# A change to a kernel

A Trainium2 kernel in Tile for eight cores. Each change is traced through the code before it is run; then its result is given, and at the end why.

## The inputs

From the reference program:

~~~python
D_MODEL = 1024
BATCH = 1
SEQ = 512
DEPTH = 1
GRID_W = 64
CTX_LEN = 256
N_MIXERS = 2
EPS = 1e-6
GLA_HEADS = 4
GLA_KDIM = D_MODEL // 2
GLA_VDIM = D_MODEL
GLA_KHEAD = GLA_KDIM // GLA_HEADS
GLA_VHEAD = GLA_VDIM // GLA_HEADS
GLA_GATE_RANK = 16
GLA_GATE_NORM = 16.0
GLA_CHUNK = 64
POOL_WINDOWS = (2, 4, 8, 16)
POOL_GROUP = D_MODEL // len(POOL_WINDOWS)
N_EXPERTS = 16
N_EXPERT_GROUPS = 4
EXPERTS_PER_GROUP = N_EXPERTS // N_EXPERT_GROUPS
TOP_K = 2
D_EXPERT = D_MODEL // 2
kernel_name = 'hybrid_gla_pool_moe_prefix_dit'
_drawn_inputs = setup_float32
def setup_float32(seed: int = 0) -> dict:
    key = jax.random.key(0)
    ks = jax.random.split(key, 24)
    n_gla = len(range(0, DEPTH, N_MIXERS))
    n_pool = len(range(1, DEPTH, N_MIXERS))
    f32 = jnp.float32
    def nrm(k, shape, fan):
        return jax.random.normal(k, shape, f32) * (fan ** -0.5)
    def rnd(k, shape, s):
        return jax.random.normal(k, shape, f32) * s
    return {
        'x': rnd(ks[0], (BATCH, SEQ, D_MODEL), 1.0),
        'c': rnd(ks[1], (BATCH, D_MODEL), 1.0),
        'ctx': rnd(ks[2], (BATCH, CTX_LEN, D_MODEL), 1.0),
        'c_ctx': rnd(ks[3], (D_MODEL,), 1.0),
        'norm1_g': 1.0 + rnd(ks[4], (DEPTH, D_MODEL), 0.02),
        'norm2_g': 1.0 + rnd(ks[5], (DEPTH, D_MODEL), 0.02),
        'w_mod': 0.5 * nrm(ks[6], (DEPTH, D_MODEL, 6 * D_MODEL), D_MODEL),
        'b_mod': rnd(ks[7], (DEPTH, 6 * D_MODEL), 0.02),
        'gla_w_in': nrm(ks[8], (n_gla, D_MODEL, 2 * GLA_KDIM + 2 * GLA_VDIM), D_MODEL),
        'gla_w_gate_a': nrm(ks[9], (n_gla, 2, D_MODEL, GLA_GATE_RANK), D_MODEL),
        'gla_w_gate_b': nrm(ks[10], (n_gla, 2, GLA_GATE_RANK, GLA_KDIM), GLA_GATE_RANK),
        'gla_b_gate': rnd(ks[11], (n_gla, 2, GLA_KDIM), 0.1),
        'gla_norm_g': 1.0 + rnd(ks[12], (n_gla, GLA_VHEAD), 0.02),
        'gla_w_out': nrm(ks[13], (n_gla, GLA_VDIM, D_MODEL), GLA_VDIM),
        'pool_w': nrm(ks[14], (n_pool, len(POOL_WINDOWS), POOL_GROUP, POOL_GROUP), POOL_GROUP),
        'pool_b': rnd(ks[15], (n_pool, len(POOL_WINDOWS), POOL_GROUP), 0.02),
        'pool_scale': 1.0 + rnd(ks[16], (n_pool, D_MODEL), 0.1),
        'w_router': nrm(ks[17], (D_MODEL, N_EXPERTS), D_MODEL),
        'b_router': rnd(ks[18], (N_EXPERTS,), 0.01),
        'w_gate_e': nrm(ks[19], (DEPTH, N_EXPERTS, D_MODEL, D_EXPERT), D_MODEL),
        'w_up_e': nrm(ks[20], (DEPTH, N_EXPERTS, D_MODEL, D_EXPERT), D_MODEL),
        'w_down_e': nrm(ks[21], (DEPTH, N_EXPERTS, D_EXPERT, D_MODEL), D_EXPERT),
        'final_g': 1.0 + rnd(ks[22], (D_MODEL,), 0.02),
    }
def setup_float32(seed=0):
    import zlib
    import numpy as np
    out = dict(_drawn_inputs(seed))
    spreads = {}
    factors = {'c_ctx': 2.894,
     'norm1_g': 3.648,
     'gla_b_gate': 3.54,
     'gla_norm_g': 18.005,
     'final_g': 7.833,
     'norm2_g': 8.0,
     'b_router': 6.634}
    for name, (base, spread) in spreads.items():
        noise = np.random.default_rng([zlib.crc32(name.encode()), seed]).standard_normal(out[name].shape)
        drawn = base * np.exp(spread * noise) if base else spread * noise
        out[name] = jnp.asarray(drawn.astype(out[name].dtype))
    for name, factor in factors.items():
        out[name] = (out[name] * factor).astype(out[name].dtype)
    return out
def setup_inputs():
    return {k: jnp.asarray(v).astype(jnp.bfloat16) for k, v in setup_float32(0).items()}
~~~

## The kernel

This version passes the check below. Parts that the changes do not touch are left out, as marked.

~~~python
import contextlib
import ml_dtypes
import numpy as np
import concourse.bass as bass
from concourse import mybir
F32 = mybir.dt.float32
BF = mybir.dt.bfloat16
U8 = mybir.dt.uint8
I32 = mybir.dt.int32
AF = mybir.ActivationFunctionType
OP = mybir.AluOpType
AX = mybir.AxisListType
ET = mybir.EngineType
GROUPS = [list(range(8))]
EPS = 1e-6
W8 = ("core_a", "core_b", "hbm")
def input_shard_spec():
    return {"w_mod": (None, W8, None), "c": (None, W8), "c_ctx": (W8,)}
def kernel(tc, ins, outs):
    nc = tc.nc
    V, A, P, T, S = nc.vector, nc.scalar, nc.gpsimd, nc.tensor, nc.sync
    out = outs[0]
    with contextlib.ExitStack() as stack:
# ... lines 24 to 29 left out
        def st(shape, dt, name, tag=None):
            return cur[0].tile(shape, dt, name=name, tag=tag or name)
        def et(shape, dt, name, tag=None):
            return early.tile(shape, dt, name=name, tag=tag or name)
        def bank(dt=F32):
            return ps.tile([128, 512] if dt == F32 else [128, 1024], dt, name="bank", tag="bank")
        def block(*outs_):
            cc = blocks.enter_context(
                tc.collective(replica_groups=GROUPS, shared_outs=list(outs_), sems=len(outs_))
            )
            sems = list(cc.sems)
            def send(dst, src, kw):
                r = sems.pop(0)
                n = cc.remote_dma_broadcast_einops(dst, src, remote_sem=r, **kw)
                return lambda: cc.wait_inc(r, n, acquire=[dst])
            return send
        def exchange(*moves):
            send = block(*[m[0] for m in moves])
            for w in [send(*m) for m in moves]:
                w()
            blocks.close()
        blocks = contextlib.ExitStack()
        AG = dict(repeat="R p f -> S p R f")
        A2A = dict(rearrange="R p S f -> S p R f")
        vc = st([128, 2], BF, "vc")
        S.dma_start(out=vc[:, 0:1], in_=ins["c"][0, :].rearrange("(p o) -> p o", o=1))
        A.dma_start(out=vc[:, 1:2], in_=ins["c_ctx"][:].rearrange("(p o) -> p o", o=1))
        wm = et([128, 6144], BF, "wm")
        S.dma_start(out=wm[:, 0:2048], in_=ins["w_mod"][0, :, 0:2048])
        edram = nc.inline_tensor(np.eye(128, dtype=np.float32), name="keye")
        idf_t = st([128, 128], F32, "idf")
        A.dma_start(out=idf_t[:], in_=edram[:, :])
        idf = idf_t[:]
        vb = st([64, 128], BF, "vb")
        A.preload_act_table_set("natural_log_exp_and_others")
        A.dma_start(out=vb[0:48, :], in_=ins["b_mod"][0, :].rearrange("(k p) -> k p", p=128))
        A.dma_start(out=vb[48:56, :], in_=ins["norm1_g"][0, :].rearrange("(k p) -> k p", p=128))
        A.dma_start(out=vb[56:64, :], in_=ins["norm2_g"][0, :].rearrange("(k p) -> k p", p=128))
        xt = et([128, 6, 1024], BF, "xt")
        S.dma_start(out=xt[:, 2:4, :], in_=ins["x"][0, 0:256, :].rearrange("(t p) d -> p t d", p=128))
        S.dma_start(out=xt[:, 4:6, :], in_=ins["x"][0, 256:512, :].rearrange("(t p) d -> p t d", p=128))
        wcat = et([128, 8, 416], BF, "wcat")
        win = ins["gla_w_in"][0]
        for z in range(2):
            S.dma_start(
                out=wcat[:, :, 16 * z : 16 * z + 16],
                in_=ins["gla_w_gate_a"][0, z].rearrange("(k p) c -> p k c", p=128),
            )
        pid = S.partition_id()
        hd = pid // 2
        half = pid % 2
        onesf_t = st([128, 128], F32, "onesf")
        P.memset(onesf_t[:], 1.0)
# ... lines 83 to 90 left out
        def warm(n):
            p = bank()
            for _ in range(n):
                T.matmul(p[:], lhsT=wz[:, 0:128], rhs=wz[:], start=True, stop=True)
        def rsq(o, i, n, scale):
            tmp = st(list(i.shape), F32, n)
            A.activation(tmp[:], i, AF.Ln, bias=epsb[0 : i.shape[0], :], scale=scale)
            A.activation(o, tmp[:], AF.Exp, scale=-0.5)
# ... lines 99 to 105 left out
        sc = st([128, 2, 2], BF, "sc")
# ... lines 107 to 127 left out
        def xtrans(t):
            pt = bank(dt=BF)
            for k in range(8):
                T.transpose(pt[:, 128 * k : 128 * k + 128], xt[:, t, 128 * k : 128 * k + 128], idb[:])
            return pt
        def xevac(t, pt, e=None):
            o, i = xT[:, :, 128 * t : 128 * t + 128], pt[:].rearrange("p (k c) -> p k c", k=8)
            if e is A:
                A.copy(o, i)
            else:
                V.tensor_copy(o, i)
        def xsq(t):
            A.activation(junk[:], xt[:, t, :], AF.Square, accum_out=ssq[:, t : t + 1])
# ... lines 141 to 160 left out
        S.dma_start(out=gatew[:], in_=mine1[0:1, 0:1])
        S.dma_start(out=wcat[:, :, 32:160], in_=win[:, bass.ds(hd * 128 + 512, 128)].rearrange("(k p) c -> p k c", p=128))
        S.dma_start(out=xt[:, 0:2, :], in_=ins["ctx"][0].rearrange("(t p) d -> p t d", p=128))
        S.dma_start(out=wcat[:, :, 288:416], in_=win[:, bass.ds(hd * 128, 128)].rearrange("(k p) c -> p k c", p=128))
        S.dma_start(out=wcat[:, :, 160:288], in_=win[:, bass.ds(pid * 128 + 1024, 128)].rearrange("(k p) c -> p k c", p=128))
        wgb = st([64, 128], BF, "wgb")
# ... lines 167 to 173 left out
        S.dma_start(out=vb2[0:2, :], in_=ins["gla_b_gate"][0, :, bass.ds(hd * 128, 128)])
        S.dma_start(out=vb2[2:4, :], in_=ins["gla_norm_g"][0].rearrange("(k p) -> k p", p=128))
# ... lines 176 to 180 left out
        S.dma_start(out=selb[:], in_=sbd[:, :])
# ... lines 182 to 184 left out
        S.dma_start(out=msk[:], in_=mdram[:, :].rearrange("p (a b) -> p a b", a=2))
        wr = st([128, 8, 1024], BF, "wr")
        S.dma_start(out=wr[:], in_=win[:, 2048:3072].rearrange("(k p) c -> p k c", p=128))
        S.dma_start(out=wm[:, 2048:6144], in_=ins["w_mod"][0, :, 2048:6144])
        wo = st([128, 8, 1024], BF, "wo")
        S.dma_start(out=wo[:], in_=ins["gla_w_out"][0].rearrange("(k p) c -> p k c", p=128))
        wrt = st([128, 8, 16], BF, "wrt")
        S.dma_start(out=wrt[:], in_=ins["w_router"].rearrange("(k p) c -> p k c", p=128))
        brt = st([64, 16], BF, "brt")
        S.dma_start(out=brt[:], in_=ins["b_router"][:].partition_broadcast(64))
        dc = np.zeros((8, 64, 400), np.float32)
        dc[:, :, 0:64] = np.triu(np.ones((64, 64)), 1)
# ... lines 197 to 201 left out
        dcb = st([64, 400], BF, "dcb")
        S.dma_start(out=dcb[:], in_=ddram[bass.ds(pid, 1)].rearrange("o a b -> (o a) b"))
        tdram = nc.inline_tensor(np.tile((-4.8e-7 * np.arange(16)).astype(np.float32), (64, 1)), name="ktie")
        tie = st([64, 16], F32, "tie")
        S.dma_start(out=tie[:], in_=tdram[:, :])
        brp = st([64, 16], F32, "brp")
        P.tensor_tensor(brp[:], brt[:], tie[:], OP.add)
        fgr = st([128, 128], BF, "fgr")
        S.dma_start(out=fgr[:], in_=ins["final_g"][bass.ds(pid * 128, 128)].partition_broadcast(128))
        w1 = st([128, 4, 8, 256], BF, "w1")
        w3 = st([128, 4, 8, 256], BF, "w3")
        for g in range(4):
            for w, nm in ((w1, "w_gate_e"), (w3, "w_up_e")):
                S.dma_start(
                    out=w[:, g],
                    in_=ins[nm][0, bass.ds(hd + 4 * g, 1), :, bass.ds(half * 256, 256)].rearrange(
                        "o (k p) c -> p (o k) c", p=128
                    ),
                )
        w2 = st([128, 4, 2, 1024], BF, "w2")
        for g in range(4):
            S.dma_start(
                out=w2[:, g],
                in_=ins["w_down_e"][0, bass.ds(hd + 4 * g, 1), bass.ds(half * 256, 256), :].rearrange(
                    "o (k p) c -> p (o k) c", p=128
                ),
            )
        rsq(rst[:, 2:6], ssq[:, 2:6], "rq0", 1.0 / 1024)
        red1 = st([128, 2, 8, 2], F32, "red1")
        V.tensor_reduce(
            red1[:].rearrange("p j k v -> p (j k v)"), every1[:].rearrange("p r f -> p f r"), axis=AX.X, op=OP.add
        )
        ma = st([128, 8, 2], F32, "ma")
        V.scalar_tensor_tensor(
            ma[:], red1[:, 1], 1.0, vbt[:, 48:56].unsqueeze(2).to_broadcast([128, 8, 2]), op0=OP.add, op1=OP.mult
        )
        sh = red1[:, 0]
        gw = [et([128, 8, 2, 2, 16], BF, f"gw{s}") for s in range(2)]
        for s in range(2):
            gt_ = et([128, 8, 32], F32, f"gt{s}")
            g4 = gt_[:].rearrange("p k (z r) -> p k z r", z=2)
            hv = (slice(0, 4), slice(4, 8)) if s == 0 else (slice(0, 8),)
            for v in hv:
                V.tensor_tensor(gt_[:, v], wcat[:, v, 0:32], ma[:, v, s : s + 1].to_broadcast([128, v.stop - v.start, 32]), OP.mult)
            for v in hv:
                V.tensor_copy(gw[s][:, v, :, 0, :], g4[:, v])
# ... lines 248 to 251 left out
        V.tensor_tensor(shb[:, :, :, 1], sh, shb[:, :, :, 0], OP.subtract)
        gz = et([128, 8, 2, 2, 16], BF, "gz")
        P.memset(gz[:], 0.0)
        P.tensor_copy(gz[:, :, :, 0, :], wcat[:, :, 0:32].rearrange("p k (z r) -> p k z r", z=2))
        rbc = et([128, 768], F32, "rbc")
        rhl = st([128, 2, 6], BF, "rhl")
        def rsplit(a, b):
            V.tensor_copy(rhl[:, 0, a:b], rst[:, a:b])
            V.tensor_tensor(rhl[:, 1, a:b], rst[:, a:b], rhl[:, 0, a:b], OP.subtract)
        plo, prb = {}, {}
        def zlow(s, t0, n):
            p = plo.get(s) or bank()
            for k in range(8):
                T.matmul(
                    p[0:64, 0:n],
                    lhsT=gw[s][:, k].rearrange("p z h r -> p (z h r)"),
                    rhs=xT[:, k, t0 : t0 + n],
                    start=(k == 0),
                    stop=(k == 7),
                )
            plo[s] = p
# ... lines 273 to 286 left out
        wl = [et([128, 8, 384], BF, "wll"), et([128, 8, 256], BF, "wlc")]
        def modhi(s, a, b, ks=range(8)):
            for k in ks:
                A.activation(wh[s][:, k, a:b], wcat[:, k, 32 + a : 32 + b], AF.Copy, scale=ma[:, k, s : s + 1])
        def modlo(s, a, b, k0=0, k1=8):
            for k in range(k0, k1):
                V.scalar_tensor_tensor(
                    wl[s][:, k, a:b],
                    wcat[:, k, 32 + a : 32 + b],
                    ma[:, k, s : s + 1],
                    wh[s][:, k, a:b],
                    op0=OP.mult,
                    op1=OP.subtract,
                )
        def proj_T(cols, s, t0, n, p=None, ks=range(8)):
            p = p or bank()
            for k in ks:
                for i, w in enumerate((wh[s], wl[s])):
                    T.matmul(
                        p[:, 0:n],
                        lhsT=w[:, k, cols : cols + 128],
                        rhs=xT[:, k, t0 : t0 + n],
                        start=(k == 0 and i == 0),
                        stop=(k == 7 and i == 1),
                    )
            return p
        LAT, CTX = (0, 256, 512), (1, 0, 256)
        zlow(*LAT)
        modhi(0, 0, 128)
        rsplit(2, 6)
        modlo(0, 0, 128)
        rbm(*LAT)
        A.copy(rbc[:, 256:768], prb[0][:])
        pb = bank()
        for k in range(8):
# ... lines 322 to 330 left out
        blo = st([64, 2], F32, "blo")
        bl2 = blt[:].rearrange("p (v h) -> p v h", h=2)
        V.tensor_tensor(blo[:], bl2[:, :, 0], bl2[:, :, 1], OP.add)
        ptc = [xtrans(0), xtrans(1)]
        xsq(0)
        xsq(1)
        rsq(rst[:, 0:2], ssq[:, 0:2], "rq1", 1.0 / 1024)
        P.tensor_tensor(wh[1][:], wcat[:, :, 32:288], ma[:, :, 1:2].to_broadcast([128, 8, 256]), OP.mult)
        prb[1], plo[1], pk_lat = bank(), bank(), bank()
        proj_T(0, *LAT, p=pk_lat, ks=range(0, 4))
        low = et([64, 768], F32, "low")
        lT = et([64, 2, 768], BF, "lT")
        def low1(s, t0, n):
            a, b = t0, t0 + n
            V.tensor_tensor(low[:, a:b], plo[s][0:64, 0:n], rbc[0:64, a:b], OP.mult)
        def low2(s, t0, n):
            a, b = t0, t0 + n
            A.activation(lT[:, 0, a:b], low[:, a:b], AF.Identity, bias=blo[:, s : s + 1])
        def low3(s, t0, n):
            a, b = t0, t0 + n
            V.scalar_tensor_tensor(
                lT[:, 1, a:b], low[:, a:b], blo[:, s : s + 1], lT[:, 0, a:b], op0=OP.add, op1=OP.subtract
            )
        low1(*LAT)
        low2(*LAT)
        xevac(0, ptc[0])
        xevac(1, ptc[1])
        low3(*LAT)
        rsplit(0, 2)
        rbm(*CTX)
        zlow(*CTX)
        modhi(0, 128, 384, range(0, 4))
        modlo(0, 128, 384, 0, 4)
        A.copy(rbc[:, 0:256], prb[1][:, 0:256])
        modhi(0, 128, 384, range(4, 8))
        low1(*CTX)
        modlo(0, 128, 384, 4, 8)
        low2(*CTX)
        low3(*CTX)
        proj_T(0, *LAT, p=pk_lat, ks=range(4, 8))
        pv2 = bank(dt=BF)
        T.transpose(pv2[:, 0:4], vb2[:], idb[0:4, 0:4])
        vbt2 = st([128, 4], F32, "vbt2")
        V.tensor_copy(vbt2[:], pv2[:, 0:4])
        nbg = st([128, 2], F32, "nbg")
        V.tensor_scalar(nbg[:], vbt2[:, 0:2], -1.0, None, op0=OP.mult)
        pzs = []
        for a, b, os_ in ((256, 768, (256, 0)), (0, 256, (0, 512))):
            for d in range(2):
                n = b - a
                pz = bank()
                for i in range(2):
                    T.matmul(
                        pz[:, 0:n],
                        lhsT=wgb[32 * d : 32 * d + 32, :],
                        rhs=lT[32 * d : 32 * d + 32, i, a:b],
                        start=(i == 0),
                        stop=(i == 1),
                    )
                pzs.append((d, os_[d], n, pz))
        pb2 = bank()
        for i, a in enumerate((32, 288)):
            for k in range(8):
                T.matmul(
                    pb2[:, 4 * i : 4 * i + 4],
                    lhsT=wcat[:, k, a : a + 128],
                    rhs=shb[:, k].rearrange("p a b -> p (a b)"),
                    start=(k == 0),
                    stop=(k == 7),
                )
        for k in range(8):
            T.matmul(
                pb2[0:4, 128:256],
                lhsT=shb[:, k].rearrange("p a b -> p (a b)"),
                rhs=wcat[:, k, 160:288],
                start=(k == 0),
                stop=(k == 7),
            )
        gx = et([128, 4, 768], F32, "gx", "xt")
        sp = [gx[:, d] for d in range(2)]
        mz = [gx[:, 2 + d] for d in range(2)]
        def logsig(d):
            for d_, o, n, pz in pzs:
                if d_ == d:
                    A.activation(sp[d][:, o : o + n], pz[:, 0:n], AF.Abs, bias=vbt2[:, d : d + 1])
                    A.activation(mz[d][:, o : o + n], pz[:, 0:n], AF.Relu, bias=nbg[:, d : d + 1], scale=-1.0)
            A.activation(sp[d], sp[d], AF.Exp, scale=-1.0)
            A.activation(sp[d], sp[d], AF.Ln, bias=oneb[:])
        logsig(0)
        pq_lat = proj_T(256, *LAT)
        kr = et([128, 768], F32, "kr")
        qr = et([128, 512], F32, "qr")
        V.tensor_tensor(kr[:, 256:768], pk_lat[:], rbc[:, 256:768], OP.mult)
        bkq = st([128, 2, 2], F32, "bkq")
        btmp = st([128, 2, 4], F32, "btmp")
# ... lines 426 to 429 left out
        V.tensor_copy(bvr[:], pb2[0:4, 128:256])
        wtmp = et([128, 8, 128], F32, "wtmp", "gt8")
        P.tensor_tensor(wtmp[:], wcat[:, :, 160:288], ma[:, :, 1:2].to_broadcast([128, 8, 128]), OP.mult)
        P.tensor_tensor(wl[1][:, :, 128:256], wtmp[:], wh[1][:, :, 128:256], OP.subtract)
        ppid = P.partition_id()
        own = bass.ds(ppid * 64 + 256, 64)
        xoT = st([128, 8, 64], F32, "xoT")
        P.tensor_copy(xoT[:], xT[:, :, own])
        rob = st([128, 64], F32, "rob")
        P.tensor_copy(rob[:], rbc[:, own])
        ho = st([128, 8, 64], F32, "ho")
        hh = st([128, 8, 64], BF, "hoh")
        hl = st([128, 8, 64], BF, "hol")
        P.tensor_tensor(ho[:], xoT[:], rob[:].unsqueeze(1).to_broadcast([128, 8, 64]), OP.mult)
        P.tensor_tensor(ho[:], ho[:], ma[:, :, 0:1].to_broadcast([128, 8, 64]), OP.mult)
        P.tensor_tensor(ho[:], ho[:], sh[:, :, 0:1].to_broadcast([128, 8, 64]), OP.add)
# ... lines 446 to 448 left out
        def gate_scan(d):
            cu = et([128, 769], F32, f"cu{d}")
            P.memset(cu[:, 0:1], 0.0)
            V.tensor_tensor_scan(cu[:, 1:769], mz[d], sp[d], 0.0, op0=OP.add, op1=OP.add)
            cv = cu[:, 1:769] if d == 0 else cu[:, 0:768]
            cus[d] = cv.rearrange("p (c t) -> p c t", t=128)
            ref = st([128, 6], F32, f"ref{d}")
            V.tensor_copy(ref[:], cus[d][:, :, 63] if d == 0 else cus[d][:, :, 64])
            refs[d] = ref
        def gate_rel(d, eng):
            eng.tensor_tensor(
                mz[d].rearrange("p (c t) -> p c t", t=128),
                cus[d],
                refs[d][:].unsqueeze(2).to_broadcast([128, 6, 128]),
                OP.subtract,
            )
            dd = st([128, 5], F32, f"dd{d}")
            eng.tensor_tensor(dd[:], refs[d][:, 1:6], refs[d][:, 0:5], OP.subtract)
            dds[d] = dd
        def gate_clamp(d):
            V.tensor_scalar(mz[d], mz[d], 1280.0, -1280.0, op0=OP.min, op1=OP.max)
        def gate_exp(d):
            m, l = mz[d], sp[d]
            sg = -1.0 / 16 if d == 0 else 1.0 / 16
            la, lb = (256, 768) if d == 0 else (0, 512)
            E = et([128, 512], F32, f"E{d}")
            A.activation(l, m, AF.Exp, scale=-sg)
            A.activation(E[:], m[:, la:lb], AF.Exp, scale=sg)
            A.activation(dds[d][:], dds[d][:], AF.Exp, scale=-1.0 / 16)
            Es[d] = E
        def gate_lat(d):
            E, l = Es[d], sp[d]
            ll = 256 if d == 0 else 0
            V.scalar_tensor_tensor(
                l[:, ll : ll + 512], kr[:, 256:768], bkq[:, 0, 0:1], l[:, ll : ll + 512], op0=OP.add, op1=OP.mult
            )
            V.scalar_tensor_tensor(E[:], qr[:], bkq[:, 1, 0:1], E[:], op0=OP.add, op1=OP.mult)
        def gate_ctx(d):
            cl = 0 if d == 0 else 512
            V.scalar_tensor_tensor(
                sp[d][:, cl : cl + 256], kr[:, 0:256], bkq[:, 0, 1:2], sp[d][:, cl : cl + 256], op0=OP.add, op1=OP.mult
            )
        va = et([128, 6, 128], F32, "va")
        bvb = st([128, 2, 128], F32, "bvb")
        def vmm(p, i, t):
            s = 1 if t < 2 else 0
            for k in range(8):
                for j, w in enumerate((wh[s], wl[s])):
                    T.matmul(
                        p[:, 128 * i : 128 * i + 128],
                        lhsT=xT[:, k, 128 * t : 128 * t + 128],
                        rhs=w[:, k, 128:256],
                        start=(k == 0 and j == 0),
                        stop=(k == 7 and j == 1),
                    )
        def vevac(p, i, t):
            V.scalar_tensor_tensor(
                va[:, t, :],
                p[:, 128 * i : 128 * i + 128],
                rst[:, t : t + 1],
                bvb[:, 1 if t < 2 else 0, :],
                op0=OP.mult,
                op1=OP.add,
            )
        def mmd(banks, w, order):
# ... lines 514 to 526 left out
            ]
        def blk(p):
            return p[:, 0:256].rearrange("p (k t) -> p k t", k=4)
        modlo(1, 0, 128)
# ... lines 531 to 581 left out
        def ktrans(d):
            ch = [0, 1, 2, 3, 4] if d == 0 else [5, 4, 3, 2, 1]
            kt = kts[d]
            pk0 = bank()
            p4 = p5[:, 128 * d : 128 * d + 128]
            for i, c in enumerate(ch):
                dst = pk0[:, 128 * i : 128 * i + 128] if i < 4 else p4
                T.transpose(dst, sp[d][:, 128 * c : 128 * c + 128], idf)
            A.copy(kt[:, 0:4, :], pk0[:].rearrange("p (c t) -> p c t", c=4))
            A.copy(kt[:, 4, :], p4)
        def states(d):
# ... lines 593 to 599 left out
            U = et([128, 5, 128], F32, f"U{d}", f"cu{d}")
# ... lines 601 to 616 left out
        for d in range(2):
            for c in range(4):
                T.matmul(
                    po[:, 128 * c : 128 * c + 128], lhsT=va[:, 2 + c, 0:128], rhs=sco[d][:, c, :], start=(d == 0 and c == 0), stop=False
                )
        for d in range(2):
            for i in range(4):
                c = i if d == 0 else 3 - i
                T.matmul(
# ... lines 626 to 628 left out
                    start=False,
                    stop=(d == 1 and i == 3),
                )
        osb = et([128, 512], F32, "osb", "qr")
        osc = float(128 ** -0.5)
        A.activation(osb[:], po[:], AF.Copy, scale=osc)
        oall = st([128, 8, 64], F32, "oall")
        every2 = st([128, 9, 32], F32, "every2")
        send = block(oall[:], every2[:, 0:8, :])
        send(oall[:], osb[:], dict(rearrange="R e (S t) -> S e R t"))()
        V.tensor_copy(every2[:, 8, :], vbt[:, 16:48])
        pm2 = bank()
        for b in range(16, 48):
            T.matmul(
                pm2[:, 2 * b - 32 : 2 * b - 30],
                lhsT=wm[:, 128 * b : 128 * b + 128],
                rhs=sc[:, 0, :],
                start=True,
                stop=True,
            )
        mine2 = st([128, 32], F32, "mine2")
        V.tensor_reduce(mine2[:], pm2[:, 0:64].rearrange("p (f h) -> p f h", h=2), axis=AX.X, op=OP.add)
        send(every2[:, 0:8, :], mine2[:], AG)()
        blocks.close()
        early_cm.__exit__(None, None, None)
        cur[0] = stack.enter_context(tc.sbuf_pool(name="late", bufs=1, reuse_waits="tile"))
        late = cur[0]
        pr = [bank(), bank()]
        rmm = mmd(pr, wr, [(h, b, k) for bs in (range(0, 4), range(4, 8)) for h in (hh, hl) for b in bs for k in range(8)])
        for m in rmm[0:96]:
            m()
        rr = st([128, 8, 64], F32, "rr")
        sr = st([128, 8, 64], F32, "sr")
        og = st([128, 8, 64], F32, "og")
        osq = st([128, 8, 64], F32, "osq")
        HV = (slice(0, 4), slice(4, 8))
        def sigm(v):
            A.activation(sr[:, v], rr[:, v], AF.Exp, scale=-1.0)
            A.activation(sr[:, v], sr[:, v], AF.Ln, bias=oneb[:])
            A.activation(sr[:, v], sr[:, v], AF.Exp, scale=-1.0)
        V.tensor_scalar(rr[:, HV[0]], blk(pr[0]), -40.0, None, op0=OP.max)
        A.activation(osq[:], oall[:], AF.Square)
        sigm(HV[0])
        oav = oall[:].rearrange("p (h v) t -> p h v t", v=2)
        ogv = og[:].rearrange("p (h v) t -> p h v t", v=2)
        for v in range(2):
            V.tensor_scalar(ogv[:, :, v, :], oav[:, :, v, :], vbt2[:, 2 + v : 3 + v], None, op0=OP.mult)
        V.tensor_tensor(og[:, HV[0]], og[:, HV[0]], rr[:, HV[0]], OP.mult)
        pss = bank()
        oqv = osq[:].rearrange("p (h v) t -> p h v t", v=2)
        for v in range(2):
            T.matmul(pss[:, 0:256].rearrange("p (h t) -> p h t", h=4), lhsT=onesf, rhs=oqv[:, :, v, :], start=(v == 0), stop=(v == 1))
        rsn = st([128, 256], F32, "rsn")
        rsq(rsn[:], pss[:, 0:256], "rqn", 1.0 / 256)
        for m in rmm[96:128]:
            m()
        rsnb = rsn[:].rearrange("p (h t) -> p h t", h=4).unsqueeze(2).to_broadcast([128, 4, 2, 64])
        gt = st([128, 8, 64], F32, "gt")
        gh = st([128, 8, 64], BF, "gth")
        gl = st([128, 8, 64], BF, "gtl")
        V.tensor_scalar(rr[:, HV[1]], blk(pr[1]), -40.0, None, op0=OP.max)
        sigm(HV[1])
        for i, v in enumerate(HV):
            if i:
                V.tensor_tensor(og[:, v], og[:, v], rr[:, v], OP.mult)
            V.tensor_tensor(ogv[:, 2 * i : 2 * i + 2], ogv[:, 2 * i : 2 * i + 2], rsnb[:, 2 * i : 2 * i + 2], OP.mult)
            V.tensor_tensor(gh[:, v], og[:, v], sr[:, v], OP.mult)
            P.tensor_tensor(gt[:, v], og[:, v], sr[:, v], OP.mult)
            V.tensor_tensor(gl[:, v], gt[:, v], gh[:, v], OP.subtract)
        red2 = st([128, 4, 8], F32, "red2")
        V.tensor_reduce(red2[:].rearrange("p j k -> p (j k)"), every2[:].rearrange("p r f -> p f r"), axis=AX.X, op=OP.add)
        a2 = st([128, 8], F32, "a2")
        V.scalar_tensor_tensor(a2[:], red2[:, 2], 1.0, vbt[:, 56:64], op0=OP.add, op1=OP.mult)
        s2b = st([128, 8, 2], BF, "s2b")
        V.tensor_copy(s2b[:, :, 0], red2[:, 1])
        V.tensor_tensor(s2b[:, :, 1], red2[:, 1], s2b[:, :, 0], OP.subtract)
        shp = st([128, 1], F32, "shp")
        P.tensor_copy(shp[:], red2[:, 1, bass.ds(ppid, 1)])
        py = [bank(), bank()]
        for m in mmd(py, wo, [(h, b, k) for k0 in (0, 4) for h in (gh, gl) for b in range(8) for k in range(k0, k0 + 4)]):
            m()
        py = [blk(p) for p in py]
        x1 = st([128, 8, 64], F32, "x1")
        t1 = st([128, 8, 64], F32, "t1")
        t1h = st([128, 8, 64], BF, "t1h")
        t1l = st([128, 8, 64], BF, "t1l")
        sq = st([128, 8, 64], F32, "sq2")
        for v in HV:
            for b in range(v.start, v.stop):
                V.scalar_tensor_tensor(x1[:, b], py[b // 4][:, b % 4], red2[:, 0, b : b + 1], xoT[:, b], op0=OP.mult, op1=OP.add)
            ab = a2[:, v].unsqueeze(2).to_broadcast([128, 4, 64])
            V.tensor_tensor(t1h[:, v], x1[:, v], ab, OP.mult)
            P.tensor_tensor(t1[:, v], x1[:, v], ab, OP.mult)
            A.activation(sq[:, v], x1[:, v], AF.Square)
        for v in HV:
            V.tensor_tensor(t1l[:, v], t1[:, v], t1h[:, v], OP.subtract)
        x1p = st([128, 8, 128], BF, "x1p")
        P.memset(x1p[:], 0.0)
        P.tensor_copy(x1p[:, :, bass.ds((ppid % 2) * 64, 64)], x1[:])
        pl, pls, plc = bank(), bank(), bank()
        for k in range(8):
            for i in range(2):
                T.matmul(
                    plc[0:64, 0:16],
                    lhsT=s2b[:, k, i : i + 1].to_broadcast([128, 64]),
                    rhs=wrt[:, k, :],
                    start=(k == 0 and i == 0),
                    stop=(k == 7 and i == 1),
                )
        pt2 = [bank(dt=BF), bank(dt=BF)]
        for v in HV:
            for k in range(v.start, v.stop):
                T.matmul(pls[0:64, 0:1], lhsT=sq[:, k, :], rhs=onesf[:, 0:1], start=(k == 0), stop=(k == 7))
# ... lines 742 to 750 left out
        rsq(r2[:], pls[0:64, 0:1], "n2q", 1.0 / 1024)
        hsend = st([64, 8, 128], BF, "hsend")
        pt2 = [p[0:64, 0:512].rearrange("p (k c) -> p k c", k=4) for p in pt2]
        gl_ = st([64, 24], BF, "gl_")
        P.memset(gl_[:], 0.0)
        sg_ = st([64, 16], F32, "sg_")
        V.scalar_tensor_tensor(sg_[:], pl[0:64, 0:16], r2[:], cE[:], op0=OP.mult, op1=OP.add)
        V.tensor_scalar(sg_[:], sg_[:], -80.0, None, op0=OP.max)
        A.activation(sg_[:], sg_[:], AF.Exp, scale=-1.0)
        A.activation(hsend[:, 0:4], pt2[0], AF.Copy, scale=r2[:])
        V.tensor_scalar(hsend[:, 4:8], pt2[1], r2[:], None, op0=OP.mult)
        A.preload_act_table_set("silu_and_others")
        V.tensor_scalar(sg_[:], sg_[:], 1.0, None, op0=OP.add)
        V.reciprocal(sg_[:], sg_[:])
        se = st([64, 16], F32, "se")
        V.tensor_tensor(se[:], sg_[:], brp[:], OP.add)
        s4 = se[:].rearrange("p (g e) -> p g e", g=4)
        pr6 = st([64, 4, 6], F32, "pr6")
        V.tensor_tensor(pr6[:, :, 0:2], s4[:, :, 0:2], s4[:, :, 2:4], OP.add)
        V.tensor_tensor(pr6[:, :, 2:5], s4[:, :, 0:3], s4[:, :, 1:4], OP.add)
        V.tensor_tensor(pr6[:, :, 5:6], s4[:, :, 0:1], s4[:, :, 3:4], OP.add)
        gsc = st([64, 4], F32, "gsc")
        V.tensor_reduce(gsc[:], pr6[:], axis=AX.X, op=OP.max)
        gb = st([64, 1], F32, "gb")
        V.tensor_reduce(gb[:], gsc[:], axis=AX.X, op=OP.max)
        V.tensor_scalar(gl_[:, 0:4], gsc[:], gb[:], None, op0=OP.is_ge)
        m1 = st([64, 4], F32, "m1")
        V.tensor_reduce(m1[:], s4, axis=AX.X, op=OP.max)
        e1 = st([64, 4, 4], F32, "e1")
        b4 = lambda ap: ap.unsqueeze(2).to_broadcast([64, 4, 4])
        V.tensor_tensor(e1[:], s4, b4(m1[:]), OP.is_equal)
        V.scalar_tensor_tensor(e1[:], e1[:], -100.0, s4, op0=OP.mult, op1=OP.add)
        m2 = st([64, 4], F32, "m2")
        V.tensor_reduce(m2[:], e1[:], axis=AX.X, op=OP.max)
        V.tensor_tensor(e1[:], s4, b4(m2[:]), OP.is_ge)
        V.tensor_tensor(e1[:], e1[:], b4(gl_[:, 0:4]), OP.mult)
        ga = st([64, 16], F32, "ga")
        gs = st([64, 1], F32, "gs")
        V.scalar_tensor_tensor(
            ga[:], sg_[:], 1.0, e1[:].rearrange("p g e -> p (g e)"), op0=OP.mult, op1=OP.mult, accum_out=gs[:]
        )
        V.reciprocal(gs[:], gs[:])
        V.tensor_scalar(gl_[:, 8:24], ga[:], gs[:], None, op0=OP.mult)
        hx = st([64, 8, 128], BF, "hx")
        galo = st([64, 8, 4], BF, "galo")
        galt = st([64, 8, 16], BF, "galt")
        exchange((hx[:], hsend[:], A2A), (galo[:], gl_[:, 0:4], AG), (galt[:], gl_[:, 8:24], AG))
        warm(8)
        ptx = bank(dt=BF)
        for k in range(8):
            T.transpose(ptx[:, 128 * k : 128 * k + 128], x1p[:, k, :], idb[:])
        xsend = st([128, 8, 128], BF, "xsend")
        A.copy(xsend[:], ptx[:].rearrange("p (k c) -> p k c", k=8))
        warm(2)
        pq = bank()
        G = galo[:]
        T.matmul(pq[0:64, 0:32].rearrange("p (r g) -> p r g", g=4), lhsT=dcb[:, 0:64], rhs=G, start=True, stop=True)
        T.matmul(pq[0:64, 32:64].rearrange("p (r g) -> p r g", g=4), lhsT=dcb[:, 64:128], rhs=G, start=True, stop=True)
        tot = st([64, 2, 4, 4], F32, "tot")
        V.tensor_copy(tot[:], pq[0:64, 32:64].rearrange("p (h r g) -> p h g r", h=2, g=4))
        zs = st([64, 16], F32, "zs")
        P.memset(zs[:], 0.0)
        inc = st([64, 2, 17], F32, "inc")
        P.memset(inc[:], 0.0)
        for h in range(2):
            V.tensor_tensor_scan(
                inc[:, h, 1:17], tot[:, h].rearrange("p g r -> p (g r)"), zs[:], 0.0, op0=OP.add, op1=OP.add
            )
        sl = st([64, 2, 4, 4], F32, "sl")
        V.tensor_tensor(
            sl[:],
            pq[0:64, 0:32].rearrange("p (h r g) -> p h r g", h=2, g=4),
            inc[:, :, 0:16].rearrange("p h (g r) -> p h r g", g=4),
            OP.add,
        )
        cnt = st([1, 2, 4], I32, "cnt")
        V.tensor_scalar(cnt[:, :, 0:2], inc[0:1, :, 4:9:4], 1.0, None, op0=OP.add)
        V.tensor_tensor(sl[:], sl[:], G.rearrange("p (h r) g -> p h r g", h=2), OP.mult)
        V.tensor_scalar(cnt[:, :, 2:4], inc[0:1, :, 8:13:4], -1.0, 257.0, op0=OP.mult, op1=OP.add)
        slot = st([64, 8], F32, "slot")
        V.tensor_reduce(slot[:], sl[:].rearrange("p h r g -> p (h r) g"), axis=AX.X, op=OP.add)
        Pt = st([64, 8, 256], BF, "Pt")
        hsm = st([128, 2, 258], BF, "hsm")
        gbc = st([128, 2, 258], BF, "gbc")
        P.memset(hsm[:], 0.0)
        P.memset(gbc[:], 0.0)
        hs = [st([128, 8, 258], BF, f"hs{h}") for h in range(2)]
        for h in range(2):
            ph = bank()
            for r in range(4):
                R = 4 * h + r
                V.tensor_scalar(Pt[:, R, :], dcb[:, 128:384], slot[:, R : R + 1], None, op0=OP.is_equal)
                T.matmul(ph[:, 0:256], lhsT=hx[:, R, :], rhs=Pt[:, R, :], start=(r == 0), stop=(r == 3))
            A.activation(hsm[:, h, 1:257], ph[:, 0:256], AF.Identity, bias=shp[:])
        x1r = st([128, 8, 128], BF, "x1r")
        exchange((hs[0][:], hsm[:, 0, :], AG), (hs[1][:], hsm[:, 1, :], AG), (x1r[:], xsend[:], A2A))
        gsel = st([64, 8, 16], F32, "gsel")
        V.tensor_tensor(gsel[:], galt[:], dcb[:, 384:400].unsqueeze(1).to_broadcast([64, 8, 16]), OP.mult)
        ghd = st([64, 8], F32, "ghd")
        V.tensor_reduce(ghd[:], gsel[:], axis=AX.X, op=OP.add)
        gbt = st([64, 8, 128], BF, "gbt")
        V.tensor_copy(gbt[:], ghd[:].unsqueeze(2).to_broadcast([64, 8, 128]))
        regs = [[T.shape_register(4 * h + g) for g in range(4)] for h in range(2)]
        _, vals = nc.values_load_multi_w_load_instructions(
            cnt[0:1].rearrange("p h g -> p (h g)"),
            engines=[ET.PE],
            min_val=1,
            max_val=257,
            skip_runtime_bounds_check_because="sums of one-hot columns over 256 tokens, plus one",
        )
        for h in range(2):
            T.move_shape(regs[h], [[(1 if g < 2 else -1, vals[4 * h + g])] for g in range(4)])
        for h in range(2):
            pg = bank()
            for r in range(4):
                T.matmul(pg[:, 0:256], lhsT=gbt[:, 4 * h + r, :], rhs=Pt[:, 4 * h + r, :], start=(r == 0), stop=(r == 3))
            A.copy(gbc[:, h, 1:257], pg[:, 0:256])
        def span(ap, h, g):
            return (ap if g < 2 else ap[:, 257::-1]).shape_from_register(regs[h][g])
        hid = st([128, 2, 2, 258], BF, "hid")
        obs = st([128, 2, 8, 256], BF, "obs")
        rb = st([128, 2, 8, 256], BF, "rb")
        def up(h, f):
            pa, pb_ = bank(), bank()
            for p, w in ((pa, w1), (pb_, w3)):
                for g in (1, 2, 0, 3):
                    for k in range(8):
                        T.matmul(
                            span(p[:, 0:258], h, g),
                            lhsT=w[:, g, k, 128 * f : 128 * f + 128],
                            rhs=span(hs[h][:, k, :], h, g),
                            start=(k == 0),
                            stop=(k == 7),
                        )
            sa = late.tile([128, 258], BF, name="sa", tag="sa", bufs=2)
            A.activation(sa[:], pa[:, 0:258], AF.Silu)
            tb = late.tile([128, 258], BF, name="tb", tag="tb", bufs=2)
            V.tensor_tensor(tb[:], pb_[:, 0:258], gbc[:, h, :], OP.mult)
            V.tensor_tensor(hid[:, h, f, :], tb[:], sa[:], OP.mult)
        def down(h, bs):
            for b in bs:
                p = bank()
                for g in (1, 2, 0, 3):
                    for f in range(2):
                        T.matmul(
                            span(p[:, 0:258], h, g),
                            lhsT=w2[:, g, f, 128 * b : 128 * b + 128],
                            rhs=span(hid[:, h, f, :], h, g),
                            start=(f == 0),
                            stop=(f == 1),
                        )
                g2 = red2[:, 3, b : b + 1]
                if b % 2:
                    V.tensor_scalar(obs[:, h, b, :], p[:, 1:257], g2, None, op0=OP.mult)
                else:
                    A.activation(obs[:, h, b, :], p[:, 1:257], AF.Copy, scale=g2)
# ... lines 907 to 912 left out
        fo = sb.tile([128, 8, 8, 128], BF, name="fo", tag="wr")
# ... lines 914 to 928 left out
        def residual(h):
            pu = [bank(), bank()]
            for i in range(2):
                for j in range(2):
                    T.matmul(pu[i][:, 0:128], lhsT=idb[:], rhs=x1r[:, 4 * h + 2 * i + j, :], start=(j == 0), stop=False)
            return pu
# ... lines 935 to 968 left out
        send = block(rb[:, 0], fall[:, 0], rb[:, 1], fall[:, 1])
# ... lines 970 to 996 left out
~~~

## The check

Each version is built for the chip and then run in the instruction-level simulator with its race detector on. The run must end, and the outputs must be finite and agree with the reference within bounds. A version can fail by a data race, a semaphore race, a deadlock, NaN or inf, wrong values, a read of memory that it has not written, or a refusal by the build. The simulator fills memory that was never written with NaN and refuses most reads of bytes that still belong to an earlier tile. Tile gives a tile its slot at its first write; tiles of one tag take their slots in the order in which the code first writes them, while other ready work may be reordered; a deadlock over slots is found when the kernel is built. The race detector takes semaphore waits and drains, with what follows from them, as order. Queue order serves between TensorE's matmuls and transposes, except in the row-tile case below; on another engine it does not order a compute instruction's write after an earlier compute instruction's read, whatever the distance. It also counts as data races, when nothing orders them, two engines on one PSUM bank and 32-partition quadrant, reads included; two matmuls from different row tiles of one tiling mode into one bank and quadrant; and two Pool instructions in which different Q7 cores both read or both write the same 16 partitions, the cores being counted from each operand's start partition. A wait on an engine's compute instruction covers its earlier compute instructions. Most reads of SBUF or PSUM bytes last written under another tensor's name are refused, padding included.

## Change 1, to the kernel above

~~~diff
--- before.py
+++ after.py
@@ -54,7 +54,7 @@
         vc = st([128, 2], BF, "vc")
         S.dma_start(out=vc[:, 0:1], in_=ins["c"][0, :].rearrange("(p o) -> p o", o=1))
         A.dma_start(out=vc[:, 1:2], in_=ins["c_ctx"][:].rearrange("(p o) -> p o", o=1))
-        wm = et([128, 6144], BF, "wm")
+        wm = st([128, 6144], BF, "wm")
         S.dma_start(out=wm[:, 0:2048], in_=ins["w_mod"][0, :, 0:2048])
         edram = nc.inline_tensor(np.eye(128, dtype=np.float32), name="keye")
         idf_t = st([128, 128], F32, "idf")
@@ -219,13 +219,6 @@
                     ),
                 )
         w2 = st([128, 4, 2, 1024], BF, "w2")
-        for g in range(4):
-            S.dma_start(
-                out=w2[:, g],
-                in_=ins["w_down_e"][0, bass.ds(hd + 4 * g, 1), bass.ds(half * 256, 256), :].rearrange(
-                    "o (k p) c -> p (o k) c", p=128
-                ),
-            )
         rsq(rst[:, 2:6], ssq[:, 2:6], "rq0", 1.0 / 1024)
         red1 = st([128, 2, 8, 2], F32, "red1")
         V.tensor_reduce(
@@ -337,7 +330,7 @@
         rsq(rst[:, 0:2], ssq[:, 0:2], "rq1", 1.0 / 1024)
         P.tensor_tensor(wh[1][:], wcat[:, :, 32:288], ma[:, :, 1:2].to_broadcast([128, 8, 256]), OP.mult)
         prb[1], plo[1], pk_lat = bank(), bank(), bank()
-        proj_T(0, *LAT, p=pk_lat, ks=range(0, 4))
+        proj_T(0, *LAT, p=pk_lat)
         low = et([64, 768], F32, "low")
         lT = et([64, 2, 768], BF, "lT")
         def low1(s, t0, n):
@@ -367,27 +360,12 @@
         modlo(0, 128, 384, 4, 8)
         low2(*CTX)
         low3(*CTX)
-        proj_T(0, *LAT, p=pk_lat, ks=range(4, 8))
         pv2 = bank(dt=BF)
         T.transpose(pv2[:, 0:4], vb2[:], idb[0:4, 0:4])
         vbt2 = st([128, 4], F32, "vbt2")
         V.tensor_copy(vbt2[:], pv2[:, 0:4])
         nbg = st([128, 2], F32, "nbg")
         V.tensor_scalar(nbg[:], vbt2[:, 0:2], -1.0, None, op0=OP.mult)
-        pzs = []
-        for a, b, os_ in ((256, 768, (256, 0)), (0, 256, (0, 512))):
-            for d in range(2):
-                n = b - a
-                pz = bank()
-                for i in range(2):
-                    T.matmul(
-                        pz[:, 0:n],
-                        lhsT=wgb[32 * d : 32 * d + 32, :],
-                        rhs=lT[32 * d : 32 * d + 32, i, a:b],
-                        start=(i == 0),
-                        stop=(i == 1),
-                    )
-                pzs.append((d, os_[d], n, pz))
         pb2 = bank()
         for i, a in enumerate((32, 288)):
             for k in range(8):
@@ -406,6 +384,22 @@
                 start=(k == 0),
                 stop=(k == 7),
             )
+        pzs = []
+        def gatez(a, b, os_):
+            for d in range(2):
+                n = b - a
+                pz = bank()
+                for i in range(2):
+                    T.matmul(
+                        pz[:, 0:n],
+                        lhsT=wgb[32 * d : 32 * d + 32, :],
+                        rhs=lT[32 * d : 32 * d + 32, i, a:b],
+                        start=(i == 0),
+                        stop=(i == 1),
+                    )
+                pzs.append((d, os_[d], n, pz))
+        gatez(256, 768, (256, 0))
+        gatez(0, 256, (0, 512))
         gx = et([128, 4, 768], F32, "gx", "xt")
         sp = [gx[:, d] for d in range(2)]
         mz = [gx[:, 2 + d] for d in range(2)]
@@ -637,19 +631,6 @@
         send = block(oall[:], every2[:, 0:8, :])
         send(oall[:], osb[:], dict(rearrange="R e (S t) -> S e R t"))()
         V.tensor_copy(every2[:, 8, :], vbt[:, 16:48])
-        pm2 = bank()
-        for b in range(16, 48):
-            T.matmul(
-                pm2[:, 2 * b - 32 : 2 * b - 30],
-                lhsT=wm[:, 128 * b : 128 * b + 128],
-                rhs=sc[:, 0, :],
-                start=True,
-                stop=True,
-            )
-        mine2 = st([128, 32], F32, "mine2")
-        V.tensor_reduce(mine2[:], pm2[:, 0:64].rearrange("p (f h) -> p f h", h=2), axis=AX.X, op=OP.add)
-        send(every2[:, 0:8, :], mine2[:], AG)()
-        blocks.close()
         early_cm.__exit__(None, None, None)
         cur[0] = stack.enter_context(tc.sbuf_pool(name="late", bufs=1, reuse_waits="tile"))
         late = cur[0]
@@ -682,18 +663,41 @@
         rsq(rsn[:], pss[:, 0:256], "rqn", 1.0 / 256)
         for m in rmm[96:128]:
             m()
+        pm2 = bank()
+        for b in range(16, 48):
+            T.matmul(
+                pm2[:, 2 * b - 32 : 2 * b - 30],
+                lhsT=wm[:, 128 * b : 128 * b + 128],
+                rhs=sc[:, 0, :],
+                start=True,
+                stop=True,
+            )
+        mine2 = st([128, 32], F32, "mine2")
+        gatew2 = st([1, 1], F32, "gatew2")
+        S.dma_start(out=gatew2[:], in_=mine2[0:1, 0:1])
+        for g in range(4):
+            S.dma_start(
+                out=w2[:, g],
+                in_=ins["w_down_e"][0, bass.ds(hd + 4 * g, 1), bass.ds(half * 256, 256), :].rearrange(
+                    "o (k p) c -> p (o k) c", p=128
+                ),
+            )
         rsnb = rsn[:].rearrange("p (h t) -> p h t", h=4).unsqueeze(2).to_broadcast([128, 4, 2, 64])
         gt = st([128, 8, 64], F32, "gt")
         gh = st([128, 8, 64], BF, "gth")
         gl = st([128, 8, 64], BF, "gtl")
-        V.tensor_scalar(rr[:, HV[1]], blk(pr[1]), -40.0, None, op0=OP.max)
-        sigm(HV[1])
         for i, v in enumerate(HV):
             if i:
                 V.tensor_tensor(og[:, v], og[:, v], rr[:, v], OP.mult)
             V.tensor_tensor(ogv[:, 2 * i : 2 * i + 2], ogv[:, 2 * i : 2 * i + 2], rsnb[:, 2 * i : 2 * i + 2], OP.mult)
             V.tensor_tensor(gh[:, v], og[:, v], sr[:, v], OP.mult)
             P.tensor_tensor(gt[:, v], og[:, v], sr[:, v], OP.mult)
+            if i == 0:
+                V.tensor_scalar(rr[:, HV[1]], blk(pr[1]), -40.0, None, op0=OP.max)
+                sigm(HV[1])
+                V.tensor_reduce(mine2[:], pm2[:, 0:64].rearrange("p (f h) -> p f h", h=2), axis=AX.X, op=OP.add)
+                send(every2[:, 0:8, :], mine2[:], AG)()
+                blocks.close()
             V.tensor_tensor(gl[:, v], gt[:, v], gh[:, v], OP.subtract)
         red2 = st([128, 4, 8], F32, "red2")
         V.tensor_reduce(red2[:].rearrange("p j k -> p (j k)"), every2[:].rearrange("p r f -> p f r"), axis=AX.X, op=OP.add)
@@ -714,8 +718,10 @@
         t1l = st([128, 8, 64], BF, "t1l")
         sq = st([128, 8, 64], F32, "sq2")
         for v in HV:
-            for b in range(v.start, v.stop):
-                V.scalar_tensor_tensor(x1[:, b], py[b // 4][:, b % 4], red2[:, 0, b : b + 1], xoT[:, b], op0=OP.mult, op1=OP.add)
+            V.tensor_tensor(x1[:, v], py[v.start // 4], red2[:, 0, v].unsqueeze(2).to_broadcast([128, 4, 64]), OP.mult)
+        for v in HV:
+            V.tensor_tensor(x1[:, v], x1[:, v], xoT[:, v], OP.add)
+        for v in HV:
             ab = a2[:, v].unsqueeze(2).to_broadcast([128, 4, 64])
             V.tensor_tensor(t1h[:, v], x1[:, v], ab, OP.mult)
             P.tensor_tensor(t1[:, v], x1[:, v], ab, OP.mult)
@@ -782,19 +788,12 @@
         V.scalar_tensor_tensor(e1[:], e1[:], -100.0, s4, op0=OP.mult, op1=OP.add)
         m2 = st([64, 4], F32, "m2")
         V.tensor_reduce(m2[:], e1[:], axis=AX.X, op=OP.max)
-        V.tensor_tensor(e1[:], s4, b4(m2[:]), OP.is_ge)
-        V.tensor_tensor(e1[:], e1[:], b4(gl_[:, 0:4]), OP.mult)
-        ga = st([64, 16], F32, "ga")
-        gs = st([64, 1], F32, "gs")
-        V.scalar_tensor_tensor(
-            ga[:], sg_[:], 1.0, e1[:].rearrange("p g e -> p (g e)"), op0=OP.mult, op1=OP.mult, accum_out=gs[:]
-        )
-        V.reciprocal(gs[:], gs[:])
-        V.tensor_scalar(gl_[:, 8:24], ga[:], gs[:], None, op0=OP.mult)
         hx = st([64, 8, 128], BF, "hx")
         galo = st([64, 8, 4], BF, "galo")
         galt = st([64, 8, 16], BF, "galt")
-        exchange((hx[:], hsend[:], A2A), (galo[:], gl_[:, 0:4], AG), (galt[:], gl_[:, 8:24], AG))
+        send = block(hx[:], galo[:], galt[:])
+        send(hx[:], hsend[:], A2A)()
+        send(galo[:], gl_[:, 0:4], AG)()
         warm(8)
         ptx = bank(dt=BF)
         for k in range(8):
@@ -824,9 +823,7 @@
             OP.add,
         )
         cnt = st([1, 2, 4], I32, "cnt")
-        V.tensor_scalar(cnt[:, :, 0:2], inc[0:1, :, 4:9:4], 1.0, None, op0=OP.add)
         V.tensor_tensor(sl[:], sl[:], G.rearrange("p (h r) g -> p h r g", h=2), OP.mult)
-        V.tensor_scalar(cnt[:, :, 2:4], inc[0:1, :, 8:13:4], -1.0, 257.0, op0=OP.mult, op1=OP.add)
         slot = st([64, 8], F32, "slot")
         V.tensor_reduce(slot[:], sl[:].rearrange("p h r g -> p (h r) g"), axis=AX.X, op=OP.add)
         Pt = st([64, 8, 256], BF, "Pt")
@@ -837,11 +834,25 @@
         hs = [st([128, 8, 258], BF, f"hs{h}") for h in range(2)]
         for h in range(2):
             ph = bank()
+            if h:
+                V.tensor_scalar(cnt[:, :, 0:2], inc[0:1, :, 4:9:4], 1.0, None, op0=OP.add)
+                V.tensor_scalar(cnt[:, :, 2:4], inc[0:1, :, 8:13:4], -1.0, 257.0, op0=OP.mult, op1=OP.add)
             for r in range(4):
                 R = 4 * h + r
                 V.tensor_scalar(Pt[:, R, :], dcb[:, 128:384], slot[:, R : R + 1], None, op0=OP.is_equal)
                 T.matmul(ph[:, 0:256], lhsT=hx[:, R, :], rhs=Pt[:, R, :], start=(r == 0), stop=(r == 3))
             A.activation(hsm[:, h, 1:257], ph[:, 0:256], AF.Identity, bias=shp[:])
+        V.tensor_tensor(e1[:], s4, b4(m2[:]), OP.is_ge)
+        V.tensor_tensor(e1[:], e1[:], b4(gl_[:, 0:4]), OP.mult)
+        ga = st([64, 16], F32, "ga")
+        gs = st([64, 1], F32, "gs")
+        V.scalar_tensor_tensor(
+            ga[:], sg_[:], 1.0, e1[:].rearrange("p g e -> p (g e)"), op0=OP.mult, op1=OP.mult, accum_out=gs[:]
+        )
+        V.reciprocal(gs[:], gs[:])
+        V.tensor_scalar(gl_[:, 8:24], ga[:], gs[:], None, op0=OP.mult)
+        send(galt[:], gl_[:, 8:24], AG)()
+        blocks.close()
         x1r = st([128, 8, 128], BF, "x1r")
         exchange((hs[0][:], hsm[:, 0, :], AG), (hs[1][:], hsm[:, 1, :], AG), (x1r[:], xsend[:], A2A))
         gsel = st([64, 8, 16], F32, "gsel")
@@ -860,19 +871,22 @@
         )
         for h in range(2):
             T.move_shape(regs[h], [[(1 if g < 2 else -1, vals[4 * h + g])] for g in range(4)])
-        for h in range(2):
-            pg = bank()
-            for r in range(4):
-                T.matmul(pg[:, 0:256], lhsT=gbt[:, 4 * h + r, :], rhs=Pt[:, 4 * h + r, :], start=(r == 0), stop=(r == 3))
-            A.copy(gbc[:, h, 1:257], pg[:, 0:256])
         def span(ap, h, g):
             return (ap if g < 2 else ap[:, 257::-1]).shape_from_register(regs[h][g])
         hid = st([128, 2, 2, 258], BF, "hid")
         obs = st([128, 2, 8, 256], BF, "obs")
         rb = st([128, 2, 8, 256], BF, "rb")
+        def gates_by_slot():
+            for h in range(2):
+                pg = bank()
+                for r in range(4):
+                    T.matmul(pg[:, 0:256], lhsT=gbt[:, 4 * h + r, :], rhs=Pt[:, 4 * h + r, :], start=(r == 0), stop=(r == 3))
+                A.copy(gbc[:, h, 1:257], pg[:, 0:256])
         def up(h, f):
             pa, pb_ = bank(), bank()
             for p, w in ((pa, w1), (pb_, w3)):
+                if h == 0 and f == 0 and w is w3:
+                    gates_by_slot()
                 for g in (1, 2, 0, 3):
                     for k in range(8):
                         T.matmul(
~~~

### Trace

**Step 1. Hunks in order.**
1. `wm` moves from `et` (early pool) to `st` (`cur[0]`, then the lasting pool): 12288 bytes per partition.
2. The four `w2` loads leave the weight preload.
3. `proj_T(0, *LAT, p=pk_lat)` runs all eight k at once; its second half disappears later.
4. The `pzs` matmuls become `gatez`, called after the `pb2` matmuls: bank order changes.
5. The `pm2` matmuls, the `mine2` reduction, the `every2` send and `blocks.close()` leave their place before the early pool's exit.
6. They return after `rmm[96:128]`, with a new tile `gatew2`, a DMA out of `mine2`, and the `w2` loads; the reduction and send sit inside the `HV` loop.
7. `rr[:, HV[1]]` and `sigm(HV[1])` move into that loop.
8. `x1` is computed by two elementwise passes per half instead of eight fused ones.
9. The gate arithmetic (`e1`, `ga`, `gs`, `gl_[:, 8:24]`) and the `galt` send move after the `hsm` loop; one block holds three sends.
10. `cnt` writes move into the h = 1 trip.
11. The `gbc` matmuls become `gates_by_slot()`, called between `pa` and `pb_` of `up(0, 0)`.

**Step 2. wm.** `cur[0]` still denotes the lasting pool at that line, so `wm` survives `early_cm.__exit__`. Does the later read find its bytes? `S.dma_start(out=wm[:, 0:2048]...)` and `wm[:, 2048:6144]` both precede the `pm2` loop, which reads columns 2048 (b = 16) to 6143 (b = 47). All were written, under the name `wm`. During the early phase the total is unchanged. Afterwards the late pool has 12288 bytes less; left-out allocations prevent a total.

**Step 3. proj_T.** Are all `wh[0]`, `wl[0]` columns 0:128 ready? `modhi(0, 0, 128)` and `modlo(0, 0, 128)` cover k = 0 to 7 and stand earlier. `start` falls at k = 0, i = 0 and `stop` at k = 7, i = 1, so one group of 16 matmuls in `pk_lat`. `xT` latent columns were already used by `zlow(*LAT)`. Closed by those two calls.

**Step 4. gatez banks.** First writes now run `pv2`, `pb2`, then four `pz`, then `pq_lat`; before they ran `pv2`, four `pz`, `pb2`, `pq_lat`. Could the change of order close a slot cycle? The allocation of `ps` is left out, but the same tiles are live before `pq_lat`, and `pb2` needs only `wcat` and `shb`, both written earlier. `wgb` and `lT` are complete before `gatez`, by `low3(*CTX)`. `logsig` still reads `pzs` afterwards. No cycle shows.

**Step 5. pm2 and mine2.** The order in which the new code issues things is:

`mine2 = st([128, 32], F32, "mine2")`
`gatew2 = st([1, 1], F32, "gatew2")`
`S.dma_start(out=gatew2[:], in_=mine2[0:1, 0:1])`

then the four `w2` loads, and only inside `for i, v in enumerate(HV)` at i = 0:

`V.tensor_reduce(mine2[:], pm2[:, 0:64]...)`.

Who writes `mine2[0:1, 0:1]` before the DMA reads it? `cur[0]` is now `late`, so `mine2` is a new tile of the late pool, with its own tag. Between its `tile()` call and the DMA there is no instruction naming `mine2` as an output: the `pm2` matmuls write PSUM, and the reduction is the only writer. Dependencies follow the traced order, so the later reduction is a write after this read, not a producer for it. The DMA therefore cannot be made to wait for the reduction; at most the reduction waits for the DMA. The early `gatew` DMA out of `mine1` is a similar gate, but the writer of `mine1` is left out; it lends nothing here, since `mine2`'s writer is printed and stands later.

The read takes four bytes of partition 0. They are either never written, or belong to whatever early-pool tile held that place. Either is a refused read. That `gatew2` is used by nothing does not help: the DMA itself reads the bytes. The tile also has no slot at that point, because a slot comes at first write, so the builder might object first; the printed lines do not settle that.

**Step 6. The open block.** `block(oall[:], every2[:, 0:8, :])` now stays open over the early pool's exit and the `rmm` work. `oall` is awaited by its send's immediate call before `osq` reads it. `every2[:, 8, :]` is outside the shared rows. The second send still precedes `red2`, which reads `every2`. `osb` is an early tile; its send is a tracked reader, so the release of its bytes waits for it. No fault follows.

**Step 7. sigm order.** At i = 0, `gh[:, 0:4]` uses `sr[:, 0:4]` from `sigm(HV[0])`. At i = 1, `og*rr` and `sr[:, 4:8]` follow the moved lines. `ogv[:, 2:4]` was filled by the two earlier `v` passes. Each read has its writer ahead.

**Step 8. x1.** `py[v.start // 4]` is index 0, then 1, each a [128, 4, 64] view; `red2[:, 0, v]` broadcasts to the same shape. Only one operand is PSUM, which the Trainium skill's PSUM page permits for VectorE. The add of `xoT` completes before `t1h`. The arithmetic is the same.

**Step 9. Three sends, one block.** Semaphores pop in the order `hx`, `galo`, `galt`, one each. `galt` is read first at `gsel`, after its awaited send. `e1` still uses `s4`, `m2` and `gl_[:, 0:4]`, none overwritten meanwhile; `gl_[:, 8:24]` does not overlap the sent columns 0:4.

**Step 10. cnt and gbc.** `cnt` is complete at h = 1, before `values_load_multi_w_load_instructions`. In `up(0, 0)`, `pa`, two `pg`, then `pb_` are first written in that order; each `pg` is evacuated by `A.copy`, which needs nothing from `pb_`. `tb` reads `gbc` afterwards.

**Step 11. Weighing.** One fault stands: the DMA out of `mine2` before its sole writer, certain on every schedule since no edge can put the writer first. The remaining moves close. The forecast is a refused read of unwritten or foreign bytes at `gatew2`, with some chance that the builder rejects the unplaced tile beforehand.

Verdict before the run: it reads memory that it has not written, or goes out of bounds (chance of passing: 4 in 100).

### Result

The version read memory that it had not written, or went out of bounds.

~~~text
concourse.bass_interp.WorkerFailure: Worker process crashed during simulation: 1 (exit code 1), 2 (exit code 1), 3 (exit code 1), 4 (exit code 1), 5 (exit code 1), 6 (exit code 1), 7 (exit code 1), 8 (exit code 1)
Worker 1 raised RuntimeError: Attempt to read data for sbuf tensor mine2_996 (id: 101) accessed memory that's potentially conflicting with
- gx_493 (line 33, id: 65)
(The other workers' errors are in this exception's `raised`, and on stderr.)
~~~

## Trying a fix

Step 5 found this fault. The refused tensor `mine2_996` (id 101) is what the `gatew2` DMA reads before the reduction, its sole writer; the bytes still belong to `gx_493` (id 65). The repair must put that DMA, and the `w2` loads it gates, after the reduction.

~~~diff
--- before.py
+++ after.py
@@ -675,12 +675,4 @@
         mine2 = st([128, 32], F32, "mine2")
         gatew2 = st([1, 1], F32, "gatew2")
-        S.dma_start(out=gatew2[:], in_=mine2[0:1, 0:1])
-        for g in range(4):
-            S.dma_start(
-                out=w2[:, g],
-                in_=ins["w_down_e"][0, bass.ds(hd + 4 * g, 1), bass.ds(half * 256, 256), :].rearrange(
-                    "o (k p) c -> p (o k) c", p=128
-                ),
-            )
         rsnb = rsn[:].rearrange("p (h t) -> p h t", h=4).unsqueeze(2).to_broadcast([128, 4, 2, 64])
         gt = st([128, 8, 64], F32, "gt")
@@ -699,4 +691,12 @@
                 send(every2[:, 0:8, :], mine2[:], AG)()
                 blocks.close()
+                S.dma_start(out=gatew2[:], in_=mine2[0:1, 0:1])
+                for g in range(4):
+                    S.dma_start(
+                        out=w2[:, g],
+                        in_=ins["w_down_e"][0, bass.ds(hd + 4 * g, 1), bass.ds(half * 256, 256), :].rearrange(
+                            "o (k p) c -> p (o k) c", p=128
+                        ),
+                    )
             V.tensor_tensor(gl[:, v], gt[:, v], gh[:, v], OP.subtract)
         red2 = st([128, 4, 8], F32, "red2")
~~~

The reduction becomes the traced producer of `mine2`, so the DMA waits for it and reads written bytes. The `w2` loads still precede `down`, and no tile is added. The failing version got through the build, so space and slots probably hold. What remains is a fault that the early stop hid, in the split blocks, the moved gate arithmetic, the bank order or the left-out lines. The printed lines show none, so passing is likely. Chance of passing: 85 in 100.

The patched version passed the check.

The run confirms the patch as a whole, while the patched version was not run on a chip. It cures the fault: `gatew2` now copies a written value, and the four `w2` loads stand behind it in the code on the same queue, as the gate intends. It keeps every part of the change and gives up only the issue of those loads ahead of the reduction. The printed lines show no second place to mend.

## Why change 1 failed

The deciding rule comes from the stated check: most reads of bytes that still belong to an earlier tile are refused, and this one was. Before the change `mine2` was written by its reduction right after the `tile()` call, its printed reader, the `every2` send, came later, and no gate read it. The change put a new reader between declaration and writer, and made `mine2` a tile of the late pool, which reuses the early pool's space.

On a chip (not run) the DMA would copy four stale bytes into `gatew2`, which no printed line reads. By the code the values would be unharmed; the gate would merely fail to hold the `w2` loads until `mine2` exists. Only the checker objects.

The trace in hindsight. The verdict before the run was right, and step 5 decided it. The run settled its two open doubts: the bytes belonged to an earlier tile, and the builder did not object to a read that stands before the tile's first write, since the simulation started.

In step 10, `pa, pb_ = bank(), bank()` precedes both `pg` calls, which the step does not mention; first-write order is what counts, so its order holds.

Steps 2 and 4 left space and bank totals open because allocations are left out; the patched version, which keeps those edits, passed.

To carry over. When a small DMA that reads a result serves as a gate for later loads, and the computation of that result is moved, check that the result's writer still stands before the gate in program order; declaring the tile above the DMA does not write it.
